# A change to a kernel

A Trainium2 kernel in raw Bass for eight cores. Each change is traced through the code before it is run; then its result is given, and at the end why.

## The inputs

From the reference program:

~~~python
D_MODEL = 1024
BATCH = 8
SEQ = 2048
DEPTH = 1
N_HEADS_A = 8
HEAD_DIM_A = 64
V_DIM_A = 2 * HEAD_DIM_A
QK_WIDTH = N_HEADS_A * 2 * HEAD_DIM_A
ATTN_WIDTH = N_HEADS_A * V_DIM_A
Q_BLOCK = 128
N_GROUPS_B = 8
CHUNK = 128
GMLP_WIDTH = 1024
GROUP_DIM_B = GMLP_WIDTH // N_GROUPS_B
N_BUCKETS = 32
MAX_DISTANCE = 128
D_FF = 2816
N_SUBLAYERS = 3
N_BRANCHES = 2
EPS = 1e-6
COL_Q = 0
COL_K = COL_Q + QK_WIDTH
COL_V = COL_K + QK_WIDTH
COL_U = COL_V + ATTN_WIDTH
COL_GV = COL_U + GMLP_WIDTH
COL_GATE = COL_GV + GMLP_WIDTH
IN_COLS = COL_GATE + N_BRANCHES * D_MODEL
kernel_name = "hybrid_diffattn_gmlp_macaron_adaln"
def setup_inputs(seed: int = 0) -> dict:
    key = jax.random.key(seed)
    ks = jax.random.split(key, 32)
    f32 = jnp.float32
    L, D = DEPTH, D_MODEL
    def nrm(k, shape, fan_in):
        return jax.random.normal(k, shape, f32) * (fan_in ** -0.5)
    def gain(k, shape):
        return 1.0 + 0.05 * jax.random.normal(k, shape, f32)
    return {
        "x": jax.random.normal(ks[0], (BATCH, SEQ, D), f32),
        "c": jax.random.normal(ks[1], (BATCH, D), f32),
        "w_ada": nrm(ks[2], (L, D, N_SUBLAYERS * 3 * D), D) * 0.5,
        "b_ada": 0.02 * jax.random.normal(ks[3], (L, N_SUBLAYERS * 3 * D), f32),
        "w_ffn1_gate": nrm(ks[4], (L, D, D_FF), D),
        "w_ffn1_up": nrm(ks[5], (L, D, D_FF), D),
        "w_ffn1_down": nrm(ks[6], (L, D_FF, D), D_FF),
        "w_in": nrm(ks[7], (L, D, IN_COLS), D),
        "q_norm_g": gain(ks[8], (L, HEAD_DIM_A)),
        "k_norm_g": gain(ks[9], (L, HEAD_DIM_A)),
        "lam_q1": 0.1 * jax.random.normal(ks[10], (L, HEAD_DIM_A), f32),
        "lam_k1": 0.1 * jax.random.normal(ks[11], (L, HEAD_DIM_A), f32),
        "lam_q2": 0.1 * jax.random.normal(ks[12], (L, HEAD_DIM_A), f32),
        "lam_k2": 0.1 * jax.random.normal(ks[13], (L, HEAD_DIM_A), f32),
        "subln_g": gain(ks[14], (L, V_DIM_A)),
        "rel_bias_table": 0.5 * jax.random.normal(ks[15], (N_BUCKETS, N_HEADS_A), f32),
        "gmlp_ln_g": gain(ks[16], (L, GMLP_WIDTH)),
        "gmlp_ln_b": 0.02 * jax.random.normal(ks[17], (L, GMLP_WIDTH), f32),
        "w_spatial": nrm(ks[18], (L, N_GROUPS_B, CHUNK, CHUNK), CHUNK),
        "b_spatial": 1.0 + 0.05 * jax.random.normal(ks[19], (L, N_GROUPS_B, CHUNK), f32),
        "w_a_proj": nrm(ks[20], (L, ATTN_WIDTH, D), ATTN_WIDTH),
        "w_b_proj": nrm(ks[21], (L, GMLP_WIDTH, D), GMLP_WIDTH),
        "w_o": nrm(ks[22], (L, D, D), D),
        "w_ffn2_gate": nrm(ks[23], (L, D, D_FF), D),
        "w_ffn2_up": nrm(ks[24], (L, D, D_FF), D),
        "w_ffn2_down": nrm(ks[25], (L, D_FF, D), D_FF),
    }
~~~

## The kernel

This version passes the check below. Parts that the changes do not touch are left out, as marked.

~~~python
import math
import numpy as np
from contextlib import ExitStack
import concourse.bass as bass
import concourse.mybir as mybir
from concourse.bass_utils import run_bass_kernel_spmd
F32 = mybir.dt.float32
BF16 = mybir.dt.bfloat16
U8 = mybir.dt.uint8
AF = mybir.ActivationFunctionType
ALU = mybir.AluOpType
D = 1024
S = 2048
DFF = 2816
NCH = 8
NT = 4
TB = 512
H = 8
EPS = 1e-6
COL_Q, COL_K, COL_V, COL_U, COL_GV, COL_GATE = 0, 1024, 2048, 3072, 4096, 5120
SLOT = 6144
NSLOT = 3
NFG = 11
LAM_INIT = 0.8 - 0.6 * math.exp(-0.3 * 0)
A_BADA = 0
A_GQ = 72
A_GK = 73
A_GSUB = 74
A_LAM = 75
A_ID = A_LAM + 256
A_GSB = A_ID + 128
NA = A_GSB + 128
B_TRI = 0
B_WST = 128
B_LNG = B_WST + 1024
B_LNB = B_LNG + 8
B_BS = B_LNB + 8
NB = B_BS + 1024
def _pk(W, c0, c1):
    n = c1 - c0
    return np.ascontiguousarray(W[:, c0:c1].reshape(8, 128, n).transpose(1, 0, 2).reshape(128, 8 * n))
Q_PLAN = {3: [("u", 0), ("b", 0), ("att", 0), ("att", 2), ("att", 4), ("att", 6), ("a", 2)],
# ... lines 43 to 45 left out
def slice_list():
    order = [("ada", k) for k in range(18)] + [("ffn1", g) for g in range(NFG)]
    order += [(k, i) for k in ("u", "gv") for i in range(2)] + [("b", i) for i in range(4)]
    order += [("att", h) for h in range(H)] + [("a", i) for i in range(4)] + [("wo", i) for i in range(2)]
    return order + [("ffn2", g) for g in range(NFG)]
def slice_size(kind):
    return {"ada": 4096, "ffn1": 6144, "ffn2": 6144, "att": 3072}.get(kind, 4096)
# ... lines 53 to 59 left out
        elif kind in ("ffn1", "ffn2"):
# ... lines 61 to 83 left out
        parts.append(a.astype(np.float32, copy=False))
    return np.ascontiguousarray(np.concatenate(parts, axis=1))
def rel_bucket_np(n):
    n = np.asarray(n)
    max_exact = 16
    nf = np.maximum(n, 1).astype(np.float32)
    large = max_exact + (np.log(nf / np.float32(max_exact)) / np.float32(math.log(128 / max_exact))
                         * np.float32(32 - max_exact)).astype(np.int32)
    large = np.minimum(large, 31)
    return np.where(n < max_exact, n, large)
def build_consts(inp):
    cA = np.zeros((128, NA), np.float32)
    cA[:, A_BADA:A_BADA + 72] = inp["b_ada"][0].reshape(72, 128).T
    cA[:, A_GQ] = np.tile(inp["q_norm_g"][0], 2)
    cA[:, A_GK] = np.tile(inp["k_norm_g"][0], 2)
# ... lines 99 to 118 left out
def slice_offsets():
    offs, o = {}, 0
    for key in slice_list():
        offs[key] = o
        o += slice_size(key[0])
    return offs, o
Q_ORDER = (7, 0, 6, 1, 5, 2, 4, 3)
UNITS = (("q", 3), ("k", 0), ("k", 1), ("k", 2), ("k", 3), ("q", 0), ("q", 2), ("q", 1))
UNIT_RANK = {("q", 3): 1, ("q", 0): 2, ("q", 2): 3, ("q", 1): 4, ("k", 0): 1, ("k", 1): 2, ("k", 2): 3, ("k", 3): 4}
MM_TURNS = (0, 8, 9, 16, 18, 24, 27, 32)
NRM_TURNS = (3, 11, 12, 19, 21, 27, 30, 35)
V_TURNS = (4, 14, 22, 29)
T0 = -20
LAG_T = 6
def attention_steps():
    return [(h, Qb, jp) for h in range(H) for Qb in Q_ORDER for jp in range(Qb + 1)]
def attention_fill():
    fill = {}
    for u in range(8):
        fill.setdefault(T0 + 2 * u, []).append(("mm", 0, u))
        fill.setdefault(T0 + 2 * u + 3, []).append(("nrm", 0, u))
    for u in range(4):
        fill.setdefault(T0 + 1 + 4 * u, []).append(("v", 0, u))
    for h in range(1, H):
        for kind, turns in (("mm", MM_TURNS), ("nrm", NRM_TURNS), ("v", V_TURNS)):
            for u, t in enumerate(turns):
                fill.setdefault(36 * (h - 1) + t, []).append((kind, h, u))
    return fill
def ring_table(order, banks):
    bank, before = {}, {}
    for n, key in enumerate(order):
        bank[key] = banks[n % len(banks)]
        before[key] = order[n - len(banks)] if n >= len(banks) else None
    return bank, before
def ffn1_steps():
    out = [("sq", 0), ("sum", 0), ("rs", 0), ("sq", 1), ("sum", 1), ("rs", 1)]
    out += [("ada", k) for k in range(4)] + [("nt", 0), ("G", 0, 0), ("G", 0, 1), ("nt", 1)]
    out += [("sq", 2), ("sum", 2), ("rs", 2), ("G", 1, 0), ("G", 1, 1), ("nt", 2)]
    out += [("sq", 3), ("sum", 3), ("rs", 3), ("G", 2, 0), ("G", 2, 1), ("nt", 3), ("G", 3, 0), ("G", 3, 1)]
    out += [("ada", 4), ("ada", 5)]
    halves = [("D", i, p) for i in range(44) for p in range(2)]
    at = 0
    def down():
        nonlocal at
        key = halves[at]
        out.append(key)
        at += 1
        i, p = key[1:]
        if p == 1 and 7 <= i <= 40 and (i - 7) % 3 == 0:
            out.append(("ada", 6 + (i - 7) // 3))
        if p == 1 and i >= 40:
            if i > 40:
                out.append(("sum", 4 + i - 41))
                out.append(("rs", 4 + i - 41))
            if i > 41:
                out.append(("mod", 4 + i - 42))
            if i < 43:
                out.append(("sq", 4 + i - 40))
    down()
    down()
    for i in range(4, 44):
        out.append(("G", i, 0))
        down()
        if i < 8:
            down()
        out.append(("G", i, 1))
        down()
    while at < 88:
        down()
    return out
def ffn2_steps():
    out = [("mod", 9), ("G", 0, 0), ("sqh", 11, 0), ("G", 0, 1), ("sqh", 11, 1)]
    for i in range(44):
        for p in range(2):
            if i < 43:
                out.append(("G", i + 1, p))
            out.append(("D", i, p))
            if (i, p) == (0, 1):
                out += [("sum", 11), ("rs", 11), ("mod", 10)]
            if (i, p) == (1, 0):
                out.append(("mod", 11))
    return out
def ffn_banks(steps):
    ring = []
    for key in steps:
        if key[0] == "D":
            ring += [("down", key[1], 4 * key[2] + d) for d in range(4)]
        elif key[0] in ("sum", "ada"):
            ring.append(key)
    return ring_table(ring, (4, 5, 6, 7))
def gmlp_steps():
    out = []
    for n in range(8):
        out += [("u", n), ("sq7", n)]
        if n == 3:
            out.append(("mod", 6))
            out.append(("mask",))
    for tt in range(16):
        for half in range(2):
            if tt < 12:
                out.append(("u", 8 + 2 * tt + half))
            out.append(("gv", tt, half))
        if tt == 0:
            out += [("sum", 7), ("rs", 7)]
        if tt == 1:
            out += [("bsm",), ("mod", 7)]
        if tt >= 1:
            out.append(("nv", tt - 1))
        if tt >= 13:
            out.append(("b", tt - 13))
        if tt >= 2:
            out.append(("f", tt - 2))
    out += [("nv", 15), ("b", 3), ("f", 14), ("b", 4), ("f", 15)]
    t = T0
    for n in range(5, 32):
        out.append(("b", n))
        if 13 <= n < 31:
            out.append(("turn", t))
            t += 1
    while t < 0:
        out.append(("turn", t))
        t += 1
    return out
def last_steps(NS):
    out = []
    for n in range(8):
        out.append(("turn", NS + n))
        if n % 2 == 0:
            out.append(("ag", n // 2))
    for n in range(32):
        out.append(("ay", n))
        if n + 4 < 32:
            out.append(("ag", n + 4))
    return out
def build_program():
    nc = bass.Bass("TRN2", target_bir_lowering=False)
    offs, WTOT = slice_offsets()
    steps = attention_steps()
    NS = len(steps)
    fill = attention_fill()
    block_of = {}
    for s, (h, Qb, jp) in enumerate(steps):
        if jp == Qb:
            block_of[s] = len(block_of)
    p_order = []
    for t in range(T0, NS + 8):
        p_order += fill.get(t, [])
        if t - LAG_T in block_of:
            p_order.append(("T", block_of[t - LAG_T]))
    F_STEPS = (ffn1_steps(), ffn2_steps())
    G_STEPS = gmlp_steps()
    A_STEPS = last_steps(NS)
    fbank, fbefore = zip(*(ffn_banks(s) for s in F_STEPS))
    pbank, pbefore = ring_table(p_order, (6, 7))
    fixes = []
    nfix = 0
    for h, Qb, jp in steps:
        nfix += 2 if jp == Qb else 1 if jp == Qb - 1 else 0
        fixes.append(nfix)
    xT_d = nc.dram_tensor("xT", [D, S], F32, kind="ExternalInput").ap()
    cv_d = nc.dram_tensor("cv", [128, 8], F32, kind="ExternalInput").ap()
    cA_d = nc.dram_tensor("cA", [128, NA], F32, kind="ExternalInput").ap()
    cB_d = nc.dram_tensor("cB", [128, NB], F32, kind="ExternalInput").ap()
    cC_d = nc.dram_tensor("cC", [32, 264], F32, kind="ExternalInput").ap()
    wb_d = nc.dram_tensor("wblob", [128, WTOT], F32, kind="ExternalInput").ap()
    out_d = nc.dram_tensor("outT", [D, S], F32, kind="ExternalOutput").ap()
    scr_h = nc.dram_tensor("ebscr", [8, 384], BF16, kind="Internal")
    xs_d = nc.dram_tensor("xspill", [NT, 128, 8 * TB], F32, kind="Internal").ap()
    xT_v = xT_d.rearrange("(c p) t -> p c t", p=128)
    out_v = out_d.rearrange("(c p) t -> p c t", p=128)
    with ExitStack() as st:
        def sem(name):
            return st.enter_context(nc.semaphore(name))
        ARENA = 212000
        arena = st.enter_context(nc.sbuf_tensor("arena", [128, ARENA], U8))
        psum = st.enter_context(nc.psum_tensor("psum", [128, 8, 512], F32))
        def view(off, dtype, n):
            nb = n * (4 if dtype == F32 else 2)
            assert off % 4 == 0 and off + nb <= ARENA, (off, nb)
            return arena[:, off:off + nb].bitcast(dtype)
        class Room:
            def __init__(self, at, end):
                self.at, self.end = at, end
            def take(self, dtype, n):
                v = view(self.at, dtype, n)
                self.at += ((n * (4 if dtype == F32 else 2) + 3) // 4) * 4
                assert self.at <= self.end, (self.at, self.end)
                return v
        X_OFF, H_OFF, W_OFF = 0, 65536, 98304
        C_OFF = W_OFF + 36864
        P_OFF = C_OFF + 9216
        U_OFF = P_OFF + 32768
        xb = [view(X_OFF + T * 16384, F32, 8 * TB).rearrange("p (c t) -> p c t", c=8) for T in range(NT)]
        hb = [view(H_OFF + T * 8192, BF16, 8 * TB).rearrange("p (c t) -> p c t", c=8) for T in range(NT)]
        def h_tok(kc, t0, n):
            return hb[t0 // TB][:, kc, t0 % TB:t0 % TB + n]
        fslot = [view(W_OFF + i * 12288, BF16, 6144) for i in range(3)]
        qslot = [view(W_OFF + i * 8192, BF16, 4096) for i in range(4)]
        ada_w = [view((H_OFF if k < 4 else P_OFF) + 8192 * (k % 4), BF16, 4096) for k in range(18)]
        q_place = {key: (s, n) for s, keys in Q_PLAN.items() for n, key in enumerate(keys)}
        room = Room(C_OFF, P_OFF)
# ... lines 320 to 335 left out
        lv = cA[:, A_LAM:A_LAM + 256]
        neg_lam = lamw[:, 4:5]
        gq = cA[:, A_GQ:A_GQ + 1]
        gk = cA[:, A_GK:A_GK + 1]
# ... lines 340 to 342 left out
            def __init__(self, at):
                r = Room(at, at + 32768)
                self.sq = [r.take(BF16, TB) for _ in range(8)]
                self.tmp = [r.take(F32, TB) for _ in range(2)]
                self.rs = [r.take(F32, TB) for _ in range(4)]
                self.sg = [r.take(F32, TB) for _ in range(2)]
                self.hid = [r.take(BF16, 2 * TB).rearrange("p (j t) -> p j t", j=2) for _ in range(4)]
# ... lines 350 to 373 left out
        VW = 130
        vhs = [room.take(BF16, 16 * VW).rearrange("p (t e) -> p t e", e=VW) for _ in range(2)]
        Eb = [room.take(BF16, 1024).rearrange("p (m q) -> p m q", m=2) for _ in range(4)]
        tb_ = [room.take(F32, 128) for _ in range(4)]
        odb = [room.take(F32, 256).rearrange("p (s e) -> p s e", s=2) for _ in range(3)]
        ogb = [room.take(F32, 256).rearrange("p (s e) -> p s e", s=2) for _ in range(3)]
        onb = [room.take(BF16, 256).rearrange("p (s e) -> p s e", s=2) for _ in range(4)]
# ... lines 381 to 432 left out
        s_ba = sem("ln_aggregates")
        s_le = sem("ln_variances")
        s_lr = sem("ln_rs")
        s_lb = sem("ln_bias")
        s_vn = sem("ln_normed")
        s_f = sem("spatial_mm")
        s_fs = sem("spatial_scaled")
        s_gu = sem("spatial_gated")
        s_gb = sem("b_gate_mm")
        s_yb = sem("b_proj_mm")
        s_tb = sem("b_gate_tanh")
        s_mb = sem("b_gated")
        s_S = sem("scores_mm")
        s_E = sem("exps")
        s_fix = sem("bias_mults")
        s_PV = sem("pv_mm")
        s_qkm = sem("qk_mm")
        s_qf = sem("qk_copied")
        s_psq = sem("qk_squares")
        s_pst = sem("qk_sums")
        s_pln = sem("qk_logs")
        s_plr = sem("qk_rs")
        s_qn = sem("q_written")
        s_kn = sem("k_written")
        s_vm = sem("v_mm")
        s_v = sem("v_written")
        s_rc = sem("softmax_recips")
        s_rn = sem("second_factors")
        s_t2 = sem("second_map_scaled")
        s_od = sem("maps_subtracted")
        s_oq = sem("subln_squares")
        s_oe = sem("subln_means")
        s_or = sem("subln_rs")
        s_og = sem("subln_gained")
        s_on = sem("subln_scaled")
        s_tr = sem("transposes")
        s_a = sem("attention_written")
        s_ga = sem("a_gate_mm")
        s_ya = sem("a_proj_mm")
        s_tg = sem("a_gate_tanh")
        s_my = sem("a_gated")
        s_m = sem("merged")
        s_o = sem("out_proj_mm")
        s_xo = sem("out_proj_added")
        s_out = sem("out_stored")
        def q_loaded(key):
            slot, n = q_place[key]
            return s_wq[slot], 16 * (n + 1)
        def q_slot(key):
            return qslot[q_place[key][0]]
        def f_slot(f, g):
            return (g + 2 * f) % 3
        def f_loaded(f, g):
            return s_wf[f_slot(f, g)], 16 * ((0, (4, 4, 3)[f_slot(f, g)])[f] + g // 3 + 1)
        def w8(ap, n):
            return ap.rearrange("p (k n) -> p k n", k=n)
        def qk_done(n):
            h, u = divmod(n, 8)
            what, T = UNITS[u]
            return (s_qn if what == "q" else s_kn), 4 * h + UNIT_RANK[UNITS[u]]
        def sp_program(sp):
            sp.dma_start(out=cA[:], in_=cA_d).then_inc(s_const, 16)
# ... lines 495 to 513 left out
            sp.dma_start(out=cBs[:], in_=cB_d).then_inc(s_cB, 16)
            sp.wait_ge(s_a, 64)
            for T in range(NT):
                sp.wait_ge(s_xs[T], 16)
# ... lines 518 to 525 left out
        def pool_ada(pool, k):
            if k >= 8:
                pool.wait_ge(s_ada, k - 3)
            pool.dma_start(out=ada_w[k][:], in_=wb_d[:, offs[("ada", k)]:offs[("ada", k)] + 4096]).then_inc(s_adaw[k % 4], 16)
        def pool_ffn(pool, f, g):
            o = offs[(("ffn1", "ffn2")[f], g)]
            sl, sm = fslot[f_slot(f, g)], s_wf[f_slot(f, g)]
            if (f, g) == (0, 0):
                pool.dma_start(out=sl[:, 0:4096], in_=wb_d[:, o:o + 4096]).then_inc(sm, 16)
                return
            if g >= 3:
                pool.wait_ge(s_down[f], 32 * (g - 2))
            pool.dma_start(out=sl[:], in_=wb_d[:, o:o + 6144]).then_inc(sm, 16)
        def pool_q(pool, key):
            n = slice_size(key[0])
            pool.dma_start(out=q_slot(key)[:, 0:n], in_=wb_d[:, offs[key]:offs[key] + n]).then_inc(q_loaded(key)[0], 16)
        def pool_norm(pool, N):
            k, T = divmod(N, 4)
            ro = norm_room[k]
            pool.wait_ge(s_rs, N + 1)
            for c in range(NCH):
                n = 8 * (N - 4) + c
                if n >= 2:
                    pool.wait_ge(s_h, n - 1)
                pool.tensor_tensor(ro.tmp[n % 2][:], xb[T][:, c, :], ro.rs[N % 4][:], ALU.mult).then_inc(s_nx, 1)
        def pool_ln(pool, tt):
            sta = stb[tt % 3]
            if tt >= 3:
                pool.wait_ge(s_vn, tt - 2)
            pool.wait_ge(s_lr, tt + 1)
            pool.tensor_scalar(sta[:, 16:17], sta[:, 12:13], sta[:, 15:16], -1.0, ALU.mult, ALU.mult).then_inc(s_lb, 1)
        def pool_turn(pool, t):
            for kind, h, u in fill.get(t - 2, []):
                if kind == "nrm" and UNITS[u][0] == "k":
                    n = 8 * h + u
                    T = UNITS[u][1]
# ... lines 562 to 564 left out
                    pool.tensor_tensor(kTs[h % 2][:, T * TB:(T + 1) * TB], qfb[n % 4][:], plrb[n % 3][:],
                                       ALU.mult).then_inc(s_kn, 1)
            for kind, h, u in fill.get(t, []):
                if kind == "mm":
                    n = 8 * h + u
                    pool.wait_ge(s_qf, n + 1)
                    if n >= 3:
                        pool.wait_ge(s_pst, n - 2)
                    pool.tensor_tensor(psqb[n % 3][:], qfb[n % 4][:], qfb[n % 4][:], ALU.mult).then_inc(s_psq, 1)
            if t - 2 in block_of:
                q = block_of[t - 2]
                pool.wait_ge(s_od, 2 * q + 2)
                pool.tensor_tensor(ogb[q % 3][:], odb[q % 3][:], gsb2, ALU.mult).then_inc(s_og, 1)
            if t - 4 in block_of:
                q = block_of[t - 4]
                rs = ssb[q % 4][:, 4:6]
                pool.wait_ge(s_or, q + 1)
# ... lines 582 to 584 left out
                pool.tensor_tensor(onb[q % 4][:], ogb[q % 3][:],
                                   bass.AP(rs.tensor, rs.offset, [list(rs.ap[0]), [1, 2], [0, 128]]),
                                   ALU.mult).then_inc(s_on, 1)
            if t >= 0 and t % 36 == 0 and 2 <= t // 36 + 2 < H:
                h = t // 36 + 2
                pool.wait_ge(s_vm, 4 * (h - 1))
# ... lines 591 to 603 left out
        def pool_program(pool):
# ... lines 605 to 678 left out
            for g in range(3, NFG):
                pool_ffn(pool, 1, g)
        def pe_norm(pe, N, bank):
            ro = norm_room[N // 4]
            for c in range(NCH):
                pe.wait_ge(s_sq, 8 * N + c + 1)
                mm = pe.matmul(psum[:, bank, :], ones_b[:], ro.sq[c][:], start=(c == 0), stop=(c == NCH - 1))
            mm.then_inc(s_sum, 1)
        def pe_ring_free(pe, f, key):
# ... lines 688 to 693 left out
            elif old[0] == "down":
                pe.wait_ge(s_res[f], 8 * old[1] + old[2] + 1)
            elif old[0] == "ada":
                pe.wait_ge(s_mod, old[1] + 1)
            else:
                pe.wait_ge(s_ln, old[1] + 1)
        def pe_ada(pe, k):
            key = ("ada", k)
# ... lines 702 to 712 left out
        def pe_gate_up(pe, f, i, j):
# ... lines 714 to 716 left out
            if T == 0 and j == 0:
                pe.wait_ge(*f_loaded(f, g))
            if g == 0 and j == 0:
                if f == 0:
                    pe.wait_ge(s_h1, 8 * (T + 1))
                else:
                    pe.wait_ge(s_h, 32 + 8 * (T + 1))
            if i > 0:
# ... lines 725 to 738 left out
        def pe_down(pe, f, i, part):
# ... lines 740 to 744 left out
            for d in range(4 * part, 4 * part + 4):
                bank = fbank[f][("down", i, d)]
                pe_ring_free(pe, f, ("down", i, d))
                for jj in range(2):
                    mm = pe.matmul(psum[:, bank, :], wd[:, jj, d * 128:(d + 1) * 128], hid[:, jj, :],
                                   start=(jj == 0), stop=(jj == 1))
                mm.then_inc(s_down[f], 1)
        def pe_ffn(pe, f):
            for key in F_STEPS[f]:
                if key[0] == "sum":
                    pe_ring_free(pe, f, key)
                    pe_norm(pe, key[1], fbank[f][key])
                elif key[0] == "ada":
                    pe_ada(pe, key[1])
                elif key[0] == "G":
                    pe_gate_up(pe, f, key[1], key[2])
                elif key[0] == "D":
                    pe_down(pe, f, key[1], key[2])
        def pe_u(pe, n):
# ... lines 764 to 770 left out
            if n >= 2:
                pe.wait_ge(s_u, n - 1)
            else:
                pe.wait_ge(s_silu[0], 88)
            for kc in range(NCH):
# ... lines 776 to 778 left out
        def pe_gv(pe, tt, half):
# ... lines 780 to 786 left out
            if n >= 2:
                pe.wait_ge(s_gv, n - 1)
            else:
                pe.wait_ge(s_res[0], 352)
                pe.wait_ge(s_mod, 18)
# ... lines 792 to 796 left out
        def pe_spatial(pe, tt):
            pe.wait_ge(s_vn, tt + 1)
            for fi in range(2):
                n = 2 * tt + fi
                if n >= 2:
                    pe.wait_ge(s_fs, 4 * (n - 1))
                else:
                    pe.wait_ge(s_bg, 8)
                for gg in range(4):
# ... lines 806 to 809 left out
        def pe_b(pe, n):
# ... lines 811 to 815 left out
            if n >= 2:
                pe.wait_ge(s_tb, n - 1)
            else:
                pe.wait_ge(s_hid[0], 88)
            for kc in range(NCH):
# ... lines 821 to 823 left out
            if n >= 2:
                pe.wait_ge(s_mb, n - 1)
            else:
                pe.wait_ge(s_u, 31 + n)
            pe.wait_ge(s_gu, 8 * (T + 1))
# ... lines 829 to 837 left out
                    pe_gv(pe, key[1], key[2])
                elif key[0] == "sum":
                    pe.wait_ge(s_res[0], 352)
                    pe.wait_ge(s_mod, 18)
                    pe_norm(pe, 7, 6)
                elif key[0] == "bsm":
                    pe.wait_ge(s_wm, 8)
                    pe.wait_ge(s_ln, 8)
                    for half in range(2):
                        pe.matmul(psum[:, 6 + half, :], ones_b[:], wTm[:, 4 * half:4 * half + 4, :],
                                  start=True, stop=True).then_inc(s_bsm, 1)
                elif key[0] == "f":
                    pe_spatial(pe, key[1])
                elif key[0] == "b":
                    pe_b(pe, key[1])
                elif key[0] == "turn":
                    if key[1] == T0:
                        pe.wait_ge(s_fs, 128)
                    pe_turn(pe, key[1])
        def pe_pbank_free(pe, key):
            old = pbefore[key]
            if old is None:
                return
            if old[0] == "mm":
                pe.wait_ge(s_qf, 8 * old[1] + old[2] + 1)
            elif old[0] == "nrm":
                pe.wait_ge(s_pln, 8 * old[1] + old[2] + 1)
            elif old[0] == "v":
                pe.wait_ge(s_v, 4 * old[1] + old[2] + 1)
            else:
                pe.wait_ge(s_a, old[1] + 1)
        def pe_projection(pe, key):
            kind, h, u = key
            bank = pbank[key]
            if kind == "mm":
                what, T = UNITS[u]
                sl = q_slot(("att", h))
                w = w8(sl[:, 0:1024] if what == "q" else sl[:, 1024:2048], 8)
                if u == 0:
                    pe.wait_ge(*q_loaded(("att", h)))
                pe_pbank_free(pe, key)
                for kc in range(NCH):
                    mm = pe.matmul(psum[:, bank, :], w[:, kc, :], hb[T][:, kc, :],
                                   start=(kc == 0), stop=(kc == NCH - 1))
                mm.then_inc(s_qkm, 1)
            elif kind == "nrm":
                n = 8 * h + u
                pe.wait_ge(s_psq, n + 1)
                pe_pbank_free(pe, key)
                pe.matmul(psum[:, bank, :], bo_b[:], psqb[n % 3][:], start=True, stop=True).then_inc(s_pst, 1)
            else:
                w = w8(q_slot(("att", h))[:, 2048:3072], 8)
                pe_pbank_free(pe, key)
                for tt in range(4):
                    t0 = (u * 4 + tt) * 128
                    for kc in range(NCH):
                        mm = pe.matmul(psum[:, bank, tt * 128:(tt + 1) * 128], h_tok(kc, t0, 128),
                                       w[:, kc, :], start=(kc == 0), stop=(kc == NCH - 1))
                mm.then_inc(s_vm, 1)
        def pe_scores(pe, s):
            h, Qb, jp = steps[s]
            qT, kT = qTs[h % 2], kTs[h % 2]
            q0 = Qb * 256
            bank = 2 * (s % 2)
            pe.wait_ge(s_qn, 4 * h + UNIT_RANK[("q", Qb // 2)])
            pe.wait_ge(s_kn, 4 * h + UNIT_RANK[("k", jp // 2)])
            if s >= 2:
                pe.wait_ge(s_E, s - 1)
            else:
                pe.wait_ge(s_mb, 32)
                pe.wait_ge(s_tb, 32)
            for jj in range(2):
                qs = 128 if (jp == Qb and jj == 1) else 0
                k0 = (2 * jp + jj) * 128
                for m in range(2):
                    mm = pe.matmul(psum[:, bank + m, jj * 256:jj * 256 + 256 - qs],
                                   kT[64 * m:64 * m + 64, k0:k0 + 128],
                                   qT[64 * m:64 * m + 64, q0 + qs:q0 + 256], start=True, stop=True)
            mm.then_inc(s_S, 1)
        def pe_values(pe, s):
            h, Qb, jp = steps[s]
            vh, E = vhs[h % 2], Eb[s % 4]
            diag = jp == Qb
            pe.wait_ge(s_E, s + 1)
            if Qb - jp <= 1:
                pe.wait_ge(s_fix, fixes[s])
            pe.wait_ge(s_v, 4 * h + jp // 2 + 1)
            if s == 0:
                pe.wait_ge(s_gv, 32)
                pe.wait_ge(s_set, 7)
            elif jp == 0:
                pe.wait_ge(s_od, 2 * block_of[s - 1] + 2)
            for sub in range(2):
                for jj in range(2):
                    if diag and jj > sub:
                        continue
                    c0 = jj * 256 + sub * 128 - (128 if (diag and jj == 1) else 0)
                    for m in range(2):
                        mm = pe.matmul(psum[:, 4 + sub, m * 129:m * 129 + 129], E[:, m, c0:c0 + 128],
                                       vh[:, 2 * jp + jj, 0:129],
                                       start=(jp == 0 and jj == 0 and m == 0), stop=(diag and jj == sub),
                                       skip_group_check=True)
            mm.then_inc(s_PV, 1)
        def pe_turn(pe, t):
            if 0 <= t + 2 < NS:
                pe_scores(pe, t + 2)
            for key in fill.get(t, []):
                pe_projection(pe, key)
            if t - LAG_T in block_of:
                q = block_of[t - LAG_T]
                key = ("T", q)
                pt = psum[:, pbank[key], 0:128].bitcast(BF16)
                pe.wait_ge(s_on, q + 1)
                pe_pbank_free(pe, key)
                for sub in range(2):
                    mm = pe.transpose(pt[:, sub * 128:(sub + 1) * 128], onb[q % 4][:, sub, :], idb[:])
                mm.then_inc(s_tr, 1)
            if 0 <= t < NS:
                pe_values(pe, t)
        def pe_last(pe):
            for key in A_STEPS:
                if key[0] == "turn":
                    pe_turn(pe, key[1])
                    continue
                n = key[1]
                i, T, dd = n // 8, (n % 8) // 2, n % 2
                w = q_slot(("a", i))
                if key[0] == "ag":
                    if n % 8 == 0:
                        pe.wait_ge(*q_loaded(("a", i)))
                    if n >= 4:
                        pe.wait_ge(s_tg, n - 3)
                    else:
                        pe.wait_ge(s_E, NS)
                    wg = w8(w[:, 2048:4096], 8)
                    for kc in range(NCH):
                        mm = pe.matmul(psum[:, n % 4, :], wg[:, kc, dd * 128:(dd + 1) * 128], hb[T][:, kc, :],
                                       start=(kc == 0), stop=(kc == NCH - 1))
                    mm.then_inc(s_ga, 1)
                else:
                    if n == 0:
                        pe.wait_ge(s_a, 64)
                    if n >= 2:
                        pe.wait_ge(s_my, n - 1)
                    else:
                        pe.wait_ge(s_od, 128)
                    wp = w8(w[:, 0:2048], 8)
                    for kc in range(NCH):
# ... lines 986 to 988 left out
        def pe_out(pe):
            for n in range(32):
# ... lines 991 to 996 left out
                if n >= 4:
                    pe.wait_ge(s_xo, n - 3)
                else:
                    pe.wait_ge(s_my, 32)
                for kc in range(NCH):
                    mm = pe.matmul(psum[:, 4 + n % 4, :], w[:, kc, (d % 4) * 128:(d % 4 + 1) * 128],
                                   mbuf[:, kc, T * TB:(T + 1) * TB], start=(kc == 0), stop=(kc == NCH - 1))
                mm.then_inc(s_o, 1)
                if d == 7 and T > 0:
                    pe.wait_ge(s_tg, 32)
                    pe.wait_ge(s_ln, 7 + T)
                    pe_norm(pe, 7 + T, 0)
        def pe_program(pe):
            pe.wait_ge(s_const, 48)
            pe.matmul(psum[0:8, 7, 0:256], cC[0:32, 0:8], cC[0:32, 8:264], start=True, stop=True).then_inc(s_ebm, 1)
            pe.wait_ge(s_set, 3)
            pe_ffn(pe, 0)
            pe_gmlp(pe)
            for t in range(NS):
                pe_turn(pe, t)
            pe_last(pe)
            pe_out(pe)
            pe_ffn(pe, 1)
        def act_squares(act, N, cs):
            k, T = divmod(N, 4)
            ro = norm_room[k]
            if cs[0] == 0:
                if k == 0:
                    act.wait_ge(s_x[T], 16)
                elif k == 1:
                    act.wait_ge(s_res[0], 8 * (40 + T) + 8)
                else:
                    act.wait_ge(s_xo, 8 * T + 8)
                    if T == 0:
# ... lines 1031 to 1033 left out
            for c in cs:
                act.activation(ro.sq[c][:], xb[T][:, c, :], AF.Square).then_inc(s_sq, 1)
        def act_rs(act, N, bank):
            ro = norm_room[N // 4]
            rs = ro.rs[N % 4]
            act.wait_ge(s_sum, N + 1)
            if 4 <= N < 8:
                act.wait_ge(s_nt, 8 * (N - 3))
            act.activation(rs[:], psum[:, bank, :], AF.Ln, bias=EPS, scale=1.0 / D).then_inc(s_ln, 1)
            act.wait_ge(s_ln, N + 1)
            act.activation(rs[:], rs[:], AF.Exp, scale=-0.5).then_inc(s_rs, 1)
        def act_h(act, T):
            ro, sh = norm_room[0], norm_sh[0]
            act.wait_ge(s_der, 1)
            act.wait_ge(s_ada, 4)
            for c in range(NCH):
                n = 8 * T + c
                act.wait_ge(s_nt, n + 1)
                act.activation(hb[T][:, c, :], ro.tmp[n % 2][:], AF.Identity, bias=sh[:, c:c + 1]).then_inc(s_h1, 1)
# ... lines 1053 to 1068 left out
        def act_gmlp(act):
            act.wait_ge(s_ada, 18)
            for key in G_STEPS:
# ... lines 1072 to 1080 left out
                elif key[0] == "gv":
# ... lines 1082 to 1084 left out
                    if tt == 0:
                        act.wait_ge(s_cB, 16)
                    if half == 0 and tt >= 2:
                        act.wait_ge(s_vn, tt - 1)
                        act.wait_ge(s_ba, tt - 1)
# ... lines 1090 to 1160 left out
        def act_out(act):
            for T in range(NT):
                if T > 0:
                    act_rs(act, 7 + T, 0)
                if T < 3:
                    act_squares(act, 8 + T, range(8))
# ... lines 1167 to 1181 left out
        def dve_mod(dve, k):
# ... lines 1183 to 1185 left out
            if k == 3:
                dve.wait_ge(s_mod, 4)
                dve.tensor_scalar(der[:, 0:8], modT[:, 8:16], 1.0, None, ALU.add).then_inc(s_der, 1)
            elif k == 5:
                dve.wait_ge(s_mod, 6)
                dve.tensor_scalar(der[:, 8:16], modT[:, 16:24], 0.5, None, ALU.mult).then_inc(s_der, 1)
            elif k == 11:
                dve.wait_ge(s_mod, 12)
                dve.tensor_scalar(der[:, 16:24], modT[:, 32:40], 1.0, None, ALU.add).then_inc(s_der, 1)
                dve.tensor_scalar(der[:, 40:48], modT[:, 40:48], 0.5, None, ALU.mult).then_inc(s_der, 1)
            elif k == 17:
                dve.wait_ge(s_mod, 18)
                dve.tensor_scalar(der[:, 24:32], modT[:, 56:64], 1.0, None, ALU.add).then_inc(s_der, 1)
                dve.tensor_scalar(der[:, 32:40], modT[:, 64:72], 0.5, None, ALU.mult).then_inc(s_der, 1)
        def dve_first_norm(dve, T):
            ro, sc = norm_room[0], norm_sc[0]
            dve.wait_ge(s_rs, T + 1)
            dve.wait_ge(s_der, 1)
            for c in range(NCH):
                n = 8 * T + c
                if n >= 2:
                    dve.wait_ge(s_h1, n - 1)
                dve.scalar_tensor_tensor(ro.tmp[n % 2][:], xb[T][:, c, :], sc[:, c:c + 1], ro.rs[T][:],
                                         ALU.mult, ALU.mult).then_inc(s_nt, 1)
        def dve_norm(dve, N):
            k, T = divmod(N, 4)
            ro, sc, sh = norm_room[k], norm_sc[k], norm_sh[k]
            dve.wait_ge(s_der, (1, 3, 5)[k])
            if k == 1:
                dve.wait_ge(s_up[0], 2 * (40 + T) + 2)
            else:
                dve.wait_ge(s_ga, 32)
            for c in range(NCH):
                n = 8 * (N - 4) + c
                dve.wait_ge(s_nx, n + 1)
                dve.tensor_scalar(hb[T][:, c, :], ro.tmp[n % 2][:], sc[:, c:c + 1], sh[:, c:c + 1],
                                  ALU.mult, ALU.add).then_inc(s_h, 1)
        def dve_hid(dve, f, i, j):
            ro = fr[f]
            n = 2 * i + j
            dve.wait_ge(s_silu[f], n + 1)
            dve.wait_ge(s_up[f], n + 1)
            if f == 0 and n == 0:
                dve.wait_ge(s_ebw, 16)
            if i >= 4 and j == 0:
                dve.wait_ge(s_down[f], 8 * (i - 3))
            dve.tensor_tensor(ro.hid[i % 4][:, j, :], ro.sg[j][:], psum[:, 2 + j, :], ALU.mult).then_inc(s_hid[f], 1)
        def dve_residual(dve, f, i, part):
            T = i % 4
            if f == 0 and i < 4 and part == 0:
                dve.wait_ge(s_x[T], 16)
                dve.wait_ge(s_der, 2)
            for d in range(4 * part, 4 * part + 4):
                dve.wait_ge(s_down[f], 8 * i + d + 1)
                if i >= 4 and d == 0:
                    dve.wait_ge(s_res[f], 8 * (i - 3))
                dve.scalar_tensor_tensor(xb[T][:, d, :], psum[:, fbank[f][("down", i, d)], :], ffn_hg[f][:, d:d + 1],
                                         xb[T][:, d, :], ALU.mult, ALU.add).then_inc(s_res[f], 1)
        def dve_ffn(dve, f):
            for key in F_STEPS[f]:
                if key[0] == "ada":
                    dve_mod(dve, key[1])
                elif key[0] == "nt":
                    dve_first_norm(dve, key[1])
                elif key[0] == "mod":
                    dve_norm(dve, key[1])
                elif key[0] == "G":
                    dve_hid(dve, f, key[1], key[2])
                elif key[0] == "D":
                    dve_residual(dve, f, key[1], key[2])
        def dve_spatial(dve, tt):
            for fi in range(2):
# ... lines 1258 to 1261 left out
                for gg in range(4):
                    g = 4 * fi + gg
                    dve.scalar_tensor_tensor(tmpb[fi][:, gg * 128:(gg + 1) * 128],
                                             psum[:, 6 + fi, gg * 128:(gg + 1) * 128], lng_c[:, g:g + 1],
                                             bs_bc[:, g * 128:(g + 1) * 128], ALU.mult, ALU.add).then_inc(s_fs, 1)
                dve.wait_ge(s_fs, 4 * (n + 1))
                dve.wait_ge(s_u, 8 * (tt // 4) + 8)
                part = gu[:, 4 * fi:4 * fi + 4, tt * 128:(tt + 1) * 128]
                dve.tensor_tensor(part, part, tmpb[fi][:].rearrange("p (g t) -> p g t", g=4),
                                  ALU.mult).then_inc(s_gu, 1)
        def dve_gmlp(dve):
            for key in G_STEPS:
                if key[0] == "mod":
                    dve_norm(dve, key[1])
                elif key[0] == "mask":
                    dve.wait_ge(s_cB, 16)
                    for g in range(8):
                        dve.tensor_tensor(wTm[:, g, :], wst[:, g, :], tri, ALU.mult).then_inc(s_wm, 1)
                elif key[0] == "bsm":
                    for half in range(2):
                        dve.wait_ge(s_bsm, half + 1)
                        for gg in range(4):
                            g = 4 * half + gg
                            part = bs_bc[:, g * 128:(g + 1) * 128]
                            dve.scalar_tensor_tensor(part, psum[:, 6 + half, gg * 128:(gg + 1) * 128],
                                                     lnb_c[:, g:g + 1], part, ALU.mult, ALU.add).then_inc(s_bg, 1)
                    dve.wait_ge(s_bg, 8)
                elif key[0] == "gv":
                    tt, half = key[1:]
                    sta = stb[tt % 3]
                    dve.wait_ge(s_gv, 2 * tt + half + 1)
                    if half == 0 and tt >= 3:
                        dve.wait_ge(s_vn, tt - 2)
                    dve.bn_stats(sta[:, half * 6:(half + 1) * 6],
# ... lines 1296 to 1301 left out
                elif key[0] == "b":
# ... lines 1303 to 1307 left out
                        dve.wait_ge(s_sum, 8)
                        dve.wait_ge(s_down[0], 352)
                    dve.scalar_tensor_tensor(mbuf[:, 2 * i + dd, T * TB:(T + 1) * TB], tbr[n % 3][:], 1.0,
                                             psum[:, n % 2, :], ALU.add, ALU.mult).then_inc(s_mb, 1)
                elif key[0] == "turn":
                    if key[1] == T0:
                        for T in range(NT):
                            dve.wait_ge(s_xs[T], 16)
                        dve.wait_ge(s_vn, 16)
                        dve.wait_ge(s_f, 32)
                        dve.wait_ge(s_gu, 32)
                        for b in range(2):
                            dve.memset(vhs[b][:, :, 128:129], 1.0).then_inc(s_set, 1)
                        dve.wait_ge(s_eb, 16 * 128)
                    dve_turn(dve, key[1])
        def dve_bias(dve, s):
            h, Qb, jp = steps[s]
            if Qb - jp > 1:
                return
            dve.wait_ge(s_E, s + 1)
            for c0, w0, wd in ((0, 0, 256), (256, 0, 128)) if jp == Qb else ((256, 128, 128),):
                a = EB2[:, h, w0:w0 + wd]
                bias = bass.AP(a.tensor, a.offset, [list(a.ap[0]), [0, 2], list(a.ap[1])])
                part = Eb[s % 4][:, :, c0:c0 + wd]
                dve.tensor_tensor(part, part, bias, ALU.mult).then_inc(s_fix, 1)
        def dve_block(dve, q):
            rc = rcb[q % 4]
            dve.reciprocal(rc[:, 0:4].rearrange("p (s m) -> p s m", s=2),
                           psum[:, 4:6, 128:258:129]).then_inc(s_rc, 1)
            dve.wait_ge(s_rc, q + 1)
            dve.tensor_scalar(rc[:, 4:6], rc[:, 1:4:2], neg_lam, None, ALU.mult).then_inc(s_rn, 1)
            dve.wait_ge(s_rn, q + 1)
            for sub in range(2):
                n = 2 * q + sub
                dve.tensor_scalar(tb_[n % 4][:], psum[:, 4 + sub, 129:257], rc[:, 4 + sub:5 + sub], None,
                                  ALU.mult).then_inc(s_t2, 1)
            if q >= 3:
                dve.wait_ge(s_og, q - 2)
            for sub in range(2):
                n = 2 * q + sub
                dve.wait_ge(s_t2, n + 1)
                dve.scalar_tensor_tensor(odb[q % 3][:, sub, :], psum[:, 4 + sub, 0:128],
                                         rc[:, 2 * sub:2 * sub + 1], tb_[n % 4][:],
                                         ALU.mult, ALU.add).then_inc(s_od, 1)
        def dve_turn(dve, t):
            if 0 <= t + 1 < NS:
                dve_bias(dve, t + 1)
            if t - 1 in block_of:
                dve.wait_ge(s_PV, t)
                dve_block(dve, block_of[t - 1])
            if t - 2 in block_of:
                q = block_of[t - 2]
                for sub in range(2):
                    dve.wait_ge(s_od, 2 * q + sub + 1)
                    if q >= 4:
                        dve.wait_ge(s_on, q - 3)
                    if q >= 1:
                        dve.wait_ge(s_oq, 2 * q + sub - 1)
                    dve.scalar_tensor_tensor(junkb[sub][:], odb[q % 3][:, sub, :], 1.0 / 128, odb[q % 3][:, sub, :],
                                             ALU.mult, ALU.mult,
                                             accum_out=ssb[q % 4][:, sub:sub + 1]).then_inc(s_oq, 1)
            for kind, h, u in fill.get(t - 2, []):
                if kind == "nrm" and UNITS[u][0] == "q":
                    n = 8 * h + u
                    T = UNITS[u][1]
                    dve.wait_ge(s_plr, n + 1)
                    if h >= 2:
                        dve.wait_ge(s_S, 36 * (h - 1))
                    dve.scalar_tensor_tensor(qTs[h % 2][:, T * TB:(T + 1) * TB], qfb[n % 4][:], gqk[:, 0:1],
                                             plrb[n % 3][:], ALU.mult, ALU.mult).then_inc(s_qn, 1)
            for key in fill.get(t, []):
                kind, h, u = key
                if kind == "mm":
                    n = 8 * h + u
                    dve.wait_ge(s_qkm, n + 1)
                    if n >= 4:
                        dve.wait_ge(*qk_done(n - 4))
                    dve.tensor_copy(qfb[n % 4][:], psum[:, pbank[key], :]).then_inc(s_qf, 1)
                elif kind == "v":
                    dve.wait_ge(s_vm, 4 * h + u + 1)
                    if h >= 2:
                        dve.wait_ge(s_PV, 36 * (h - 1))
                    dve.tensor_copy(vhs[h % 2][:, u * 4:(u + 1) * 4, 0:128],
                                    psum[:, pbank[key], :].rearrange("p (t e) -> p t e", e=128)).then_inc(s_v, 1)
            if t - LAG_T in block_of:
                q = block_of[t - LAG_T]
                h, Qb = q // 8, Q_ORDER[q % 8]
                dve.wait_ge(s_tr, q + 1)
                if q == 0:
                    dve.wait_ge(s_yb, 32)
                dve.tensor_copy(bufA[:, h, Qb * 256:(Qb + 1) * 256],
                                psum[:, pbank[("T", q)], 0:128].bitcast(BF16)).then_inc(s_a, 1)
        def dve_last(dve):
            for key in A_STEPS:
                if key[0] == "turn":
                    dve_turn(dve, key[1])
                elif key[0] == "ay":
                    n = key[1]
                    i, T, dd = n // 8, (n % 8) // 2, n % 2
                    part = mbuf[:, 2 * i + dd, T * TB:(T + 1) * TB]
                    if n == 0:
                        dve.wait_ge(s_mb, 32)
                    dve.wait_ge(s_tg, n + 1)
                    dve.wait_ge(s_ya, n + 1)
                    dve.scalar_tensor_tensor(tya[n % 2][:], tga[n % 4][:], 1.0, psum[:, 4 + n % 2, :],
                                             ALU.add, ALU.mult).then_inc(s_my, 1)
                    dve.wait_ge(s_my, n + 1)
                    dve.tensor_tensor(part, tya[n % 2][:], part, ALU.add).then_inc(s_m, 1)
        def dve_out(dve):
            for n in range(32):
                T, d = divmod(n, 8)
                dve.wait_ge(s_o, n + 1)
                if d == 0:
                    dve.wait_ge(s_xr[T], 16)
                dve.scalar_tensor_tensor(xb[T][:, d, :], psum[:, 4 + n % 4, :], g1h[:, d:d + 1], xb[T][:, d, :],
                                         ALU.mult, ALU.add).then_inc(s_xo, 1)
                if n == 23:
                    dve_norm(dve, 8)
        def dve_program(dve):
# ... lines 1427 to 1433 left out
            dve.tensor_copy(idb[:], cA[:, A_ID:A_ID + 128])
            dve.tensor_tensor(gqk[:], gq, gk, ALU.mult)
            dve.tensor_scalar(gsb[:], cA[:, A_GSB:A_GSB + 128], 1.0 - LAM_INIT, None, ALU.mult)
            dve.tensor_tensor(lamtmp[:, 0:64], lv[:, 0:64], lv[:, 64:128], ALU.mult).then_inc(s_lam, 1)
            dve.tensor_tensor(lamtmp[:, 64:128], lv[:, 128:192], lv[:, 192:256], ALU.mult).then_inc(s_lam, 1)
            dve.wait_ge(s_lam, 2)
            dve.reduce_sum(lamw[:, 0:1], lamtmp[:, 0:64], mybir.AxisListType.X).then_inc(s_lam, 1)
# ... lines 1441 to 1443 left out
            dve.wait_ge(s_lam, 5)
            dve.tensor_scalar(lamw[:, 4:5], lamw[:, 4:5], -LAM_INIT, None, ALU.add).then_inc(s_lam, 1)
            dve_ffn(dve, 0)
            dve_gmlp(dve)
# ... lines 1448 to 1459 left out
_CACHE = {}
# ... lines 1461 to 1477 left out
~~~

## The check

Each version is built for the chip and then run in the instruction-level simulator with its race detector on. The run must end, and the outputs must be finite and agree with the reference within bounds. A version can fail by a data race, a semaphore race, a deadlock, NaN or inf, wrong values, a read of memory that it has not written, or a refusal by the build. The simulator fills memory that was never written with NaN and refuses most reads of bytes that still belong to an earlier tile.

## Change 1, to the kernel above

~~~diff
--- before.py
+++ after.py
@@ -263,13 +263,11 @@
     p_order = []
     for t in range(T0, NS + 8):
         p_order += fill.get(t, [])
-        if t - LAG_T in block_of:
-            p_order.append(("T", block_of[t - LAG_T]))
     F_STEPS = (ffn1_steps(), ffn2_steps())
     G_STEPS = gmlp_steps()
     A_STEPS = last_steps(NS)
     fbank, fbefore = zip(*(ffn_banks(s) for s in F_STEPS))
-    pbank, pbefore = ring_table(p_order, (6, 7))
+    pbank, pbefore = ring_table(p_order, (7,))
     fixes = []
     nfix = 0
     for h, Qb, jp in steps:
@@ -457,7 +455,6 @@
         s_vm = sem("v_mm")
         s_v = sem("v_written")
         s_rc = sem("softmax_recips")
-        s_rn = sem("second_factors")
         s_t2 = sem("second_map_scaled")
         s_od = sem("maps_subtracted")
         s_oq = sem("subln_squares")
@@ -862,10 +859,8 @@
                 pe.wait_ge(s_qf, 8 * old[1] + old[2] + 1)
             elif old[0] == "nrm":
                 pe.wait_ge(s_pln, 8 * old[1] + old[2] + 1)
-            elif old[0] == "v":
+            else:
                 pe.wait_ge(s_v, 4 * old[1] + old[2] + 1)
-            else:
-                pe.wait_ge(s_a, old[1] + 1)
         def pe_projection(pe, key):
             kind, h, u = key
             bank = pbank[key]
@@ -925,15 +920,17 @@
             if s == 0:
                 pe.wait_ge(s_gv, 32)
                 pe.wait_ge(s_set, 7)
-            elif jp == 0:
-                pe.wait_ge(s_od, 2 * block_of[s - 1] + 2)
+            q = block_of[s + Qb - jp]
             for sub in range(2):
+                n = 2 * q + sub
+                if jp == 0 and n >= 3:
+                    pe.wait_ge(s_od, n - 2)
                 for jj in range(2):
                     if diag and jj > sub:
                         continue
                     c0 = jj * 256 + sub * 128 - (128 if (diag and jj == 1) else 0)
                     for m in range(2):
-                        mm = pe.matmul(psum[:, 4 + sub, m * 129:m * 129 + 129], E[:, m, c0:c0 + 128],
+                        mm = pe.matmul(psum[:, 4 + n % 3, m * 129:m * 129 + 129], E[:, m, c0:c0 + 128],
                                        vh[:, 2 * jp + jj, 0:129],
                                        start=(jp == 0 and jj == 0 and m == 0), stop=(diag and jj == sub),
                                        skip_group_check=True)
@@ -945,10 +942,10 @@
                 pe_projection(pe, key)
             if t - LAG_T in block_of:
                 q = block_of[t - LAG_T]
-                key = ("T", q)
-                pt = psum[:, pbank[key], 0:128].bitcast(BF16)
+                pt = psum[:, 4 + q % 3, 258:386].bitcast(BF16)
                 pe.wait_ge(s_on, q + 1)
-                pe_pbank_free(pe, key)
+                if q >= 3:
+                    pe.wait_ge(s_a, q - 2)
                 for sub in range(2):
                     mm = pe.transpose(pt[:, sub * 128:(sub + 1) * 128], onb[q % 4][:, sub, :], idb[:])
                 mm.then_inc(s_tr, 1)
@@ -1332,21 +1329,17 @@
                 dve.tensor_tensor(part, part, bias, ALU.mult).then_inc(s_fix, 1)
         def dve_block(dve, q):
             rc = rcb[q % 4]
-            dve.reciprocal(rc[:, 0:4].rearrange("p (s m) -> p s m", s=2),
-                           psum[:, 4:6, 128:258:129]).then_inc(s_rc, 1)
-            dve.wait_ge(s_rc, q + 1)
-            dve.tensor_scalar(rc[:, 4:6], rc[:, 1:4:2], neg_lam, None, ALU.mult).then_inc(s_rn, 1)
-            dve.wait_ge(s_rn, q + 1)
-            for sub in range(2):
-                n = 2 * q + sub
-                dve.tensor_scalar(tb_[n % 4][:], psum[:, 4 + sub, 129:257], rc[:, 4 + sub:5 + sub], None,
-                                  ALU.mult).then_inc(s_t2, 1)
             if q >= 3:
                 dve.wait_ge(s_og, q - 2)
             for sub in range(2):
                 n = 2 * q + sub
+                bank = 4 + n % 3
+                dve.reciprocal(rc[:, 2 * sub:2 * sub + 2], psum[:, bank, 128:258:129]).then_inc(s_rc, 1)
+                dve.wait_ge(s_rc, n + 1)
+                dve.tensor_scalar(tb_[n % 4][:], psum[:, bank, 129:257], rc[:, 2 * sub + 1:2 * sub + 2], neg_lam,
+                                  ALU.mult, ALU.mult).then_inc(s_t2, 1)
                 dve.wait_ge(s_t2, n + 1)
-                dve.scalar_tensor_tensor(odb[q % 3][:, sub, :], psum[:, 4 + sub, 0:128],
+                dve.scalar_tensor_tensor(odb[q % 3][:, sub, :], psum[:, bank, 0:128],
                                          rc[:, 2 * sub:2 * sub + 1], tb_[n % 4][:],
                                          ALU.mult, ALU.add).then_inc(s_od, 1)
         def dve_turn(dve, t):
@@ -1396,7 +1389,7 @@
                 if q == 0:
                     dve.wait_ge(s_yb, 32)
                 dve.tensor_copy(bufA[:, h, Qb * 256:(Qb + 1) * 256],
-                                psum[:, pbank[("T", q)], 0:128].bitcast(BF16)).then_inc(s_a, 1)
+                                psum[:, 4 + q % 3, 258:386].bitcast(BF16)).then_inc(s_a, 1)
         def dve_last(dve):
             for key in A_STEPS:
                 if key[0] == "turn":
~~~

### Trace

1. The hunks, in order.
- `p_order` no longer holds `("T", q)`, and the projection ring becomes the single bank `(7,)`.
- Semaphore `s_rn` is removed.
- `pe_pbank_free` loses its T branch, so "v" becomes the else case.
- `pe_values` uses bank `4 + n % 3` with `n = 2 * q + sub`, and waits `s_od >= n - 2` when `jp == 0 and n >= 3`.
- Transposes move to columns 258:386 of bank `4 + q % 3`, with a wait `s_a >= q - 2` when `q >= 3`.
- `dve_block` takes one reciprocal per sub (`s_rc` now counts per n) and folds `neg_lam` into the second-map scale.
- The DVE copy to `bufA` reads the new transpose place.

2. Ring of one bank. Does PE wait on something that needs PE to move first? At t=27 the fill is mm (u=5), then nrm. PE runs mm, and nrm then waits `s_qf` for that mm. In DVE turn 27, `dve_bias(28)` needs `s_E` 29, whose scores were issued in PE turn 26; a block end would need `s_PV` 27, from PE turn 26. The copy then raises `s_qf`. No cycle appears in the printed lines. The Ln that raises `s_pln` is in `act_turn`, which is left out. The first and last trips (t=-20: no predecessor; the h=7 items: predecessor in order) use the same waits.

3. `s_rn` and its users. The printed uses are all removed. `rc[:, 4:6]` is no longer written, and no printed line reads it. `s_rc` now counts `n + 1`, and the only printed wait matches it.

4. Operands of `dve_block`. The reciprocal reads `psum[:, bank, 128:258:129]`, columns 128 and 257, which are the two row sums. `tensor_scalar` takes two [P,1] scalars, `rc[:, 2*sub+1]` and `neg_lam`; `rc` must be fp32 for the dtypes to match, and its allocation is left out. Each instruction has one PSUM tensor input. The arithmetic matches the old form: map two is multiplied by recip and neg_lam. The `s_rc` and `s_t2` waits cover the same-engine reads.

5. Reuse of the three PV banks. n uses bank `4 + n % 3`; its previous owner is n-3, whose `s_od` count is n-2, exactly the wait. Block 1 (n=2,3) takes banks 6 and 4; n=3 waits `s_od >= 1`. Block 2 (n=4,5) takes banks 5 and 6 and waits for 2 and 3. Last block q=63 (n=126,127): banks 4 and 5, waits 124 and 125. First use of bank 6 at n=2 has no `s_od` wait, but PE waited `s_fs >= 128` at T0, so the spatial reads of bank 6 are over. Banks 4 and 5 at n=0,1 are covered by `s_gv >= 32`. This part is ordered for PV against PV.

6. Transpose columns. Each PV output takes columns 0:258, and the transpose takes 258:386, 128 fp32 columns viewed as 256 bf16. Columns are disjoint and within the bank. Reuse of the columns is from q-3, closed by `s_a >= q - 2`.

7. Bank sharing of transposes with the open PV group. Lengths of one head's blocks are 8,1,7,2,6,3,5,4, ending at steps 7, 8, 15, 17, 23, 26, 31 and 35. Transposes occur six turns later.
- q=0: t=13, bank 4. Block 2 (steps 9..15) is open in banks 5 and 6. Bank 4's last owner n=3 was read by DVE in turn 9, before the `s_oq` of block 0 on the same FIFO engine; the chain to `s_on` passes through ACT lines that are left out. No open group is touched.
- q=1: t=14, bank `4 + 1 % 3` = 5. Block 2's sub 0 is n=4, bank `4 + 4 % 3` = 5. Step 14 is jp=5 of Qb=6, so that group is open: steps 9..13 have accumulated and steps 14 and 15 are still to come.
So the transpose of q=1 falls into a bank whose PV sum is half done.

8. What orders the DVE copy of q=1 against PE? In PE turn 14, the transpose raises `s_tr` to 2 and PE goes straight to `pe_values(pe, 14)`. Its waits are `s_E >= 15`, `s_fix >= fixes[14]`, `s_v`, and no `s_od` because jp=5. DVE in turn 14 waits `s_tr >= 2` and runs `tensor_copy` from `psum[:, 5, 258:386]`. Could an earlier wait imply the copy? The bias multiply for step 14 is issued in DVE turn 13, and step 15's at the head of turn 14; both come before the copy. So neither orders `pe_values` of 14 or 15 after it. `s_a >= 2` is first required by the transpose of q=4, much later. PE therefore writes bank 5, all 128 partitions, while DVE may read the same bank.

9. Do disjoint columns excuse this? The Trainium skill's PSUM page states that a TensorE write and a VectorE read of one bank × quadrant at the same time is a collision even at disjoint columns, and asks for guarding by bank. The old code kept T in the projection ring, where the next user waited for `s_a`; that wait is gone. This is a PSUM bank conflict.

10. Independent fault in the same place. The PSUM page also states that a PE transpose of 2-byte elements clears the bank's written bits whatever its flag. In bank 5 at t=14 the bits of columns 0:258 are cleared while n=4's sum is open. The next matmul of `pe_values(14)` has `start=False` (`jp == 0` is false), finds bits clear and overwrites: the contributions of steps 9 to 13 are lost, for numerator and row sum alike. The result is finite but wrong for that query block. This holds on every schedule, since PE order is fixed.

11. Other trips, briefly. q=2: t=21, bank 6; block 4 (n=8,9, steps 18..23) holds banks 6 and 4, so n=8 is open at jp=3: hit again. q=3: t=23, bank 4, with n=9 open there at its diagonal step. The pattern repeats over heads. No unwritten bytes are read by the copies.

12. Forecast. Both faults begin at turn 14 and share one cause, the transpose parked in a live accumulation bank. The lost partial sums are certain on every schedule and would show in the final comparison. The unguarded PE write against the DVE read in bank 5 is likewise unordered by any printed wait, and the race detector would report it during the run, before any output is compared. The forecast is a PSUM bank conflict first, with wrong values as the close alternative should the detector judge by bytes rather than banks.

Verdict before the run: it fails with a data race (chance of passing: 5 in 100).

### Result

The version failed with a data race.

~~~text
PsumBankConflict: PSUM bank conflict (core 0): DVE READ(psum) and the earlier PE WRITE(psum) both use PSUM bank 5, partitions 0-31, and nothing orders them: the earlier instruction is PE instruction #4382 and engine DVE is only synchronized with PE instructions through #4378.
Prior Instruction I-5536 :  PE Matmult out=[dt.float32@psum_set+2689:[[4096, 128], [1, 129]]] in=[dt.bfloat16@arena_set+9622:[[106000, 128], [1, 129]], dt.bfloat16@arena_set+15168:[[106000, 128], [1, 128]]] start_tensor_calc=False stop_tensor_calc=False tile_size=(128, 128) tile_position=(0, 0) 
Current Instruction I-20351 : DVE TensorCopy out=[dt.bfloat16@arena_set+72192:[[106000, 128], [1, 256]]] in=[dt.bfloat16@psum_set+5636:[[8192, 128], [1, 256]]]  update:S[attention_written]++1
~~~

## Trying a fix

Steps 7 and 8 found it: psum_set+5636 counts bf16, so fp32 2818 is bank 5, column 258, the q=1 copy; the PE write at 2689 is bank 5, column 129, of n=4. The transposes need a bank without an open sum; bank 7's ring supplies it with its waits.

~~~diff
--- before.py
+++ after.py
@@ -264,4 +264,6 @@
     for t in range(T0, NS + 8):
         p_order += fill.get(t, [])
+        if t - LAG_T in block_of:
+            p_order.append(("T", block_of[t - LAG_T]))
     F_STEPS = (ffn1_steps(), ffn2_steps())
     G_STEPS = gmlp_steps()
@@ -860,6 +862,8 @@
             elif old[0] == "nrm":
                 pe.wait_ge(s_pln, 8 * old[1] + old[2] + 1)
+            elif old[0] == "v":
+                pe.wait_ge(s_v, 4 * old[1] + old[2] + 1)
             else:
-                pe.wait_ge(s_v, 4 * old[1] + old[2] + 1)
+                pe.wait_ge(s_a, old[1] + 1)
         def pe_projection(pe, key):
             kind, h, u = key
@@ -943,8 +947,8 @@
             if t - LAG_T in block_of:
                 q = block_of[t - LAG_T]
-                pt = psum[:, 4 + q % 3, 258:386].bitcast(BF16)
+                key = ("T", q)
+                pt = psum[:, pbank[key], 0:128].bitcast(BF16)
                 pe.wait_ge(s_on, q + 1)
-                if q >= 3:
-                    pe.wait_ge(s_a, q - 2)
+                pe_pbank_free(pe, key)
                 for sub in range(2):
                     mm = pe.transpose(pt[:, sub * 128:(sub + 1) * 128], onb[q % 4][:, sub, :], idb[:])
@@ -1390,5 +1394,5 @@
                     dve.wait_ge(s_yb, 32)
                 dve.tensor_copy(bufA[:, h, Qb * 256:(Qb + 1) * 256],
-                                psum[:, 4 + q % 3, 258:386].bitcast(BF16)).then_inc(s_a, 1)
+                                psum[:, pbank[("T", q)], 0:128].bitcast(BF16)).then_inc(s_a, 1)
         def dve_last(dve):
             for key in A_STEPS:
~~~

Every user of bank 7 now waits for the reader of the one before it, and the three PV banks hold only PV sums, so both the conflict and the cleared bits go. The new risk is a deadlock: at turn 21 the transpose waits for s_pln of a sum issued in the same turn, and the ACT lines that raise it are left out. DVE's printed order, projection copy before transpose copy, matches p_order, which makes a pass likely. Chance of passing: 85 in 100.

The patched version passed the check.

The run confirms the moved transposes, the one-bank ring with its restored waits and the three PV banks together; no hunk ran alone, and the patched version was not run on a chip. The patch cures the fault. It gives up the transposes' place outside the ring: PE now waits there for the reader of bank 7's last user before `pe_values`. "Every user of bank 7" is false for the first, which `if old is None:` lets through; PE's `s_fs` wait of 128 covers it.

## Why change 1 failed

The Trainium skill's PSUM page decides the case: a PE write and a DVE read of one bank and quadrant must be ordered, even at disjoint columns. Before the change the transposes lay in banks that held no PV sum, and `pe.wait_ge(s_a, old[1] + 1)` held the next user of the bank.

On the chip the output would be wrong: the same page says that a PE transpose of 2-byte elements clears the bank's written bits, so the open sum loses its earlier steps, and that reads which do collide mostly return wrong data (not run).

The trace in hindsight. The forecast was right, by the right cause. Steps 7 and 8 decided it.

Step 2 has two false statements. One is "At t=27 the fill is mm (u=5)": in `MM_TURNS` 27 is u=6; u=5 is the nrm unit there. The other is that `dve_bias(28)` needs `s_E` 29: step 28 is jp=1 of Qb=4, so `if Qb - jp > 1:` returns before the wait. Its conclusion is unaffected.

Step 11's "The pattern repeats over heads" is too strong. Each head moves the transpose bank by 8 % 3 = 2 and the PV banks by 16 % 3 = 1, so q=17 takes bank 6 while block 18 (n=36, 37) sums in banks 4 and 5. The hits it lists for q=2 and q=3 are right.

Steps 2, 4, 5 and 7 rested partly on left-out lines: the Ln in `act_turn`, the allocation of `rc`, the banks that `s_gv` covers, and the ACT chain. The patched version keeps the one-bank ring, now with the transposes in it, and the three PV banks. Its pass bears out the conclusions of steps 2, 4 and 5 in the simulator.

The wrong values of step 10 were never seen, since the failing run stopped at the conflict. The patched version lacks that fault, because each group in bank 7 is complete before a transpose enters the bank.

To carry over. When a transpose or other PE output moves into spare columns of an accumulation bank, list which group is open in that bank at that turn. Check both that each reader is ordered against the PE writes to its bank and quadrant before and after it, and that neither a 2-byte transpose nor a matmul with `start=True` clears the open group's written bits.
